# A change to a kernel

A Trainium2 kernel in raw Bass. Each change is traced through the code before it is run; then its result is given, and at the end why.

## The inputs

From the reference program:

~~~python
D_MODEL = 1024
BATCH = 1
SEQ = 512
DEPTH = 1
GRID_W = 64
CTX_LEN = 256
D_MIX = D_MODEL
ML_HEADS = 4
ML_HEAD_DIM = 128
ML_WIDTH = ML_HEADS * ML_HEAD_DIM
HG_HEADS = 4
HG_HEAD_DIM = 128
HG_WIDTH = HG_HEADS * HG_HEAD_DIM
ML_COLS = 4 * ML_WIDTH + 4 * ML_HEADS
HG_COLS = 5 * HG_WIDTH
IN_COLS = ML_COLS + HG_COLS
CONV_W = 3
D_FF = 2816
ML_CHUNK = 64
HG_CHUNK = 32
N_MOD = 6
EPS = 1e-6
F32 = jnp.float32
DEPTH_2 = 2
SB_HEADS = 4
SB_HEAD_DIM = 64
Q_BLOCK = 128
RET_HEADS = 4
RET_QK_DIM = 64
RET_V_DIM = 128
RET_CHUNK = 128
ROPE_BASE = 10000.0
POOL_GROUPS = 4
POOL_GROUP_DIM = 64
POOL_WINDOWS = (2, 4, 8, 16)
N_BRANCHES = 3
SB_W = SB_HEADS * SB_HEAD_DIM
RET_QK_W = RET_HEADS * RET_QK_DIM
RET_V_W = RET_HEADS * RET_V_DIM
POOL_W = POOL_GROUPS * POOL_GROUP_DIM
SPLITS = (SB_W, SB_W, SB_W, RET_QK_W, RET_QK_W, RET_V_W, RET_V_W, POOL_W, N_BRANCHES * D_MODEL)
D_IN = SB_W * 3 + RET_QK_W * 2 + RET_V_W * 2 + POOL_W + N_BRANCHES * D_MODEL
def setup_inputs(seed=0):
    out = dict(first_inputs(seed))
    for name, value in second_inputs(seed + 1).items():
        if name != "x":
            out[name + "_2"] = value
    return out
def setup_inputs(seed=0):
    import zlib
    import numpy as np
    out = dict(_drawn_inputs(seed))
    spreads = {}
    factors = {'mlstm_norm_w': 3.033,
     'hgrn_lb_logits': 8.0,
     'g_ffn1_2': 4.332,
     'pool_scale_2': 23.045,
     'g_ffn2_2': 38.364,
     'g_final_2': 22.72,
     'g_mix_2': 4.499}
    for name, (base, spread) in spreads.items():
        noise = np.random.default_rng([zlib.crc32(name.encode()), seed]).standard_normal(out[name].shape)
        drawn = base * np.exp(spread * noise) if base else spread * noise
        out[name] = __import__('jax').numpy.asarray(drawn.astype(out[name].dtype))
    for name, factor in factors.items():
        out[name] = (out[name] * factor).astype(out[name].dtype)
    return out
~~~

## The kernel

This version passes the check below. Parts that the changes do not touch are left out, as marked.

~~~python
from contextlib import ExitStack
import concourse.bass as bass
import numpy as np
from concourse import mybir
F32 = mybir.dt.float32
F32R = mybir.dt.float32r
U8 = mybir.dt.uint8
ALU = mybir.AluOpType
ACT = mybir.ActivationFunctionType
P = 128
D = 1024
KD = D // P
T = 512
# ... lines 14 to 17 left out
SLAB = 256
SB_HEADS, SB_DIM = 4, 64
RET_HEADS, RET_DIM = 4, 64
# ... lines 21 to 25 left out
PAD = 16
LIVE = [T - P * j for j in range(TT)]
LIVE_AT = [sum(LIVE[:j]) for j in range(TT)]
LIVE_ALL = sum(LIVE)
CT = 256
CTT = CT // P
TA = T + CT
TAT = TA // P
GRID = (T // 64, 64)
ML_HEADS, HG_HEADS = 4, 4
# ... lines 36 to 39 left out
N_MOD = 6
MOD_TILES = N_MOD * KD
MOD_W = 2 * D
# ... lines 43 to 49 stand in the diff
        ("mk", ML_W + SLAB), ("mv", 2 * ML_W + SLAB), ("mo", 3 * ML_W + SLAB)]
       + [(n, HG_AT + o + e) for n, o in (("hq", 0), ("zf", ML_W), ("zb", 2 * ML_W), ("hv", 3 * ML_W), ("hg", 4 * ML_W)) for e in (0, SLAB)])
MV_AT, GATE_AT, MO_AT, CONV_SLABS = (1, 8), 2, (5, 9), (0, 4, 6, 7)
IN1_SLABS = len(IN1)
OUT1_SLABS = D // SLAB
COL_AT, n_col = {}, 0
for name_, width_ in (("g_ffn1", 16), ("g_mix", 16), ("g_ffn2", 16), ("g_final", 8), ("pool_scale", 4), ("norm1", 8), ("norm2", 8),
# ... lines 57 to 61 left out
HG_N = 2 * HG_HEADS
HG_STEPS = 6 * 2 * HG_HEADS + HG_HEADS
MOD_AT = (2, 5, 6, 8, 10, 11, 12, 16, 17, 18, 19, 22, 24, 25, 26)
# ... lines 65 to 70 stand in the diff
uses_, ctx_uses_ = [0, 1], [0, 0]
for i_, (name_, _) in enumerate(IN1):
    p_ = (0, 1, 0, 0, 1, 0, 1, 0, 1, 0)[i_] if i_ < 10 else i_ % 2
# ... lines 74 to 98 left out
LATC = (slice(CT, TA), slice(0, T))
CTXC = (slice(0, CT), slice(T, TA))
# ... lines 101 to 142 left out
def build(nc, io):
    with ExitStack() as ctx:
        base = [(nc.sbuf_base + 63) // 64 * 64]
        def place(name, shape, dt, at=None):
            size = int(np.prod(shape[1:])) * (1 if dt == U8 else 4)
            if at is None:
                at = base[0]
                base[0] = (at + size + 63) // 64 * 64
            return nc.alloc_sbuf_tensor_at(name, shape, dt, offset=at)
        def sem(name):
            return ctx.enter_context(nc.semaphore(name))
        x = place("x", [P, KD, T], F32)
        hh = place("hh", [P, KD, T], F32R)
        hl = place("hl", [P, KD, T], F32R)
        raw_at = base[0]
        raw = [place(f"raw{b}", [P, 8, SLAB], F32) for b in range(2)]
        whi = [place(f"whi{b}", [P, 8, SLAB], F32R) for b in range(2)]
# ... lines 160 to 166 stand in the diff
        sum1 = place("sum1", [P, KD // 2, P], F32, arena + 16 * TILE)
        sum3 = place("sum3", [P, KD // 2, P], F32, arena + 17 * TILE)
        snap71 = place("snap71", [P, T], F32, arena + 18 * TILE)
        snap5 = place("snap5", [P, HALF_T], F32, arena + 19 * TILE)
        snapq = place("snapq", [P, HALF_T], F32, arena + 19 * TILE + TILE // 2)
        hid = place("hid", [P, KF, T], F32, arena + KF * TILE)
        tdiff = place("tdiff", [P, 4, KD // 2, HALF_T], F32, arena + (KF + 6) * TILE)
        ygain = place("ygain", [P, KD, T], F32, arena + (KF + 14) * TILE)
# ... lines 175 to 177 left out
        sq = [place(f"sq{b}", [P, T], F32, scratch + b * TILE) for b in range(2)]
        std = place("std", [P, T], F32, scratch + 2 * TILE)
        rstd = place("rstd", [P, T], F32, scratch + 3 * TILE)
        ident = place("ident", [P, P], F32)
# ... lines 182 to 189 left out
        silc = place("silc", [P, KD, 32], F32)
        modc = place("modc", [P, MOD_TILES, 2], F32)
        wsc = place("wsc", [P, 3, KD], F32)
# ... lines 193 to 204 left out
        ch = tile_at("ch", [P, KD, CT], 0, F32R)
        cl = tile_at("cl", [P, KD, CT], 4, F32R)
        cx = tile_at("cx", [P, KD, CT], 8)
        xn = tile_at("xn", [P, KD, T], 0)
        modrow = [place("modrow0", [P, MOD_W // 4], F32, raw_at - 4 * TILE), place("modrow1", [P, MOD_W // 4], F32, int(raw_at - 2.75 * TILE))]
# ... lines 210 to 213 left out
        GI = [tile_at(f"gi{d}", [32 * d + 4, TA], 28.0625 + 1.5 * d)[32 * d:32 * d + 4] for d in range(2)]
        GF = [tile_at(f"gf{d}", [32 * d + 4, TA], 31.0625 + 1.5 * d)[32 * d:32 * d + 4] for d in range(2)]
# ... lines 216 to 279 left out
        sp_ = tile_at("sp", [P, LIVE_ALL], 27)
# ... lines 281 to 315 left out
        pm = [ctx.enter_context(nc.psum_tensor(f"pm{b}", [P, 2, T], F32)) for b in range(2)]
        pa = [ctx.enter_context(nc.psum_tensor(f"pa{b}", [P, T], F32)) for b in range(4)]
        raw_loaded = [sem("raw_loaded0"), sem("raw_loaded1")]
# ... lines 319 to 321 left out
        pm_free = [sem("pm_free0"), sem("pm_free1")]
        sq_done, sq_added, sq_summed, std_done, rstd_done = sem("sq_done"), sem("sq_added"), sem("sq_summed"), sem("std_done"), sem("rstd_done")
        hn_done, hh_done, hl_done = sem("hn_done"), sem("hh_done"), sem("hl_done")
# ... lines 325 to 327 left out
        x_act, x_dve = sem("x_act"), sem("x_dve")
        const_loaded, const_made = sem("const_loaded"), sem("const_made")
# ... lines 330 to 337 stand in the diff
        gates_copied, gact, gstep, gtr, gcol_done = (
            sem("gates_copied"), sem("gact"), sem("gstep"), sem("gtr"), sem("gcol_done"))
# ... lines 340 to 374 left out
        def cols(name, at, n=1):
            return col[:, COL_AT[name] + at:COL_AT[name] + at + n]
        def mod_col(part, k, ctx_=0):
            return modc[:, KD * part + k, ctx_:ctx_ + 1]
# ... lines 379 to 400 left out
        def ret_scores(p, j):
            if j == 2:
                return pm[0][:, p, 0:LIVE[2]]
            bank = pa[2 * p + (j > 0)]
# ... lines 405 to 407 left out
        def conv_channels(c):
            name, at = IN1[CONV_SLABS[c]]
            return at // P
        def mod_turned_to(n):
            tiles = slice(MOD_TILES1 * n, MOD_TILES1 * n + MOD_TILES1)
            bias = cols("b_mod", MOD_TILES1 * n, MOD_TILES1).rearrange("p (g t o) -> p t g o", g=4, o=1).to_broadcast([P, 4, 4, 2])
            return modc[:, tiles, :].rearrange("p (g t) j -> p t g j", g=4), bias
        def mod_columns(bank):
            return bank[:, 0:2 * MOD_TILES1].rearrange("p (t g j) -> p t g j", t=4, j=2)
# ... lines 417 to 435 left out
        def level_keys(h, m):
            half = 2 ** m
            return by_halves(hkeys[:], TA * h, HG_HEADS * TA + half, T // (2 * half), half)
        def level_queries(h, m, c):
            half = 2 ** m
# ... lines 441 to 491 left out
        def slab_view(w, l, c0):
            return w[l].rearrange("(k p) n -> p k n", p=P)[:, :, c0:c0 + SLAB] if isinstance(c0, int) else \
                w[l].rearrange("(k p) n -> p k n", p=P)[:, :, bass.ds(c0, SLAB)]
        block = ctx.enter_context(nc.Block())
        @block.sync
        def _(sp):
            def down_loads(s1, w):
                with sp.Fori(0, KD // 2) as j:
                    for b in range(2):
                        for i in range(2):
                            sp.wait_ge(split_done, s1 + 2 * b + i - 1 + 4 * j)
                            sp.sem_inc(stick, 1)
                            sp.dma_start(raw[i][:].rearrange("p k n -> p (k n)")[:, 0:DOWN_K * P].rearrange("p (k n) -> p k n", n=P),
                                         w[b][:, :, bass.ds(2 * P * j + P * i, P)]).then_inc(raw_loaded[i], 16)
# ... lines 506 to 521 stand in the diff
                if i >= 2:
                    sp.wait_ge(split_done, 2 + i - 1)
                if name == "gate":
                    sp.dma_start(raw[i % 2][:].rearrange("p k n -> p (k n)")[:, 0:KD // 2 * P], io["w_gate"][c0]).then_inc(raw_loaded[i % 2], 16)
                else:
                    sp.dma_start(raw[i % 2][:], slab_view(io["w_in"], 0, c0)).then_inc(raw_loaded[i % 2], 16)
            for i in range(KD, MOD_LOADS):
# ... lines 529 to 532 left out
                else:
                    sp.wait_ge(mod_used, i - 2)
                b = mod_buffer(i)
                sp.dma_start(modbuf[b], wm[i % KD][:, MOD_W * (i // KD):MOD_W * (i // KD) + MOD_W]).then_inc(mod_loaded[b], 16)
                if i == 2 * KD - 1:
                    sp.wait_ge(mod_used, KD + 1)
                    sp.dma_start(raw[0][:], slab_view(io["w_out"], 0, 0)).then_inc(raw_loaded[0], 16)
            for i in range(1, OUT1_SLABS):
                if i == 1:
                    sp.wait_ge(mod_used, MOD_LOADS - 2)
                else:
                    sp.wait_ge(split_done, OUT1_AT + i - 1)
                sp.dma_start(raw[i % 2][:], slab_view(io["w_out"], 0, SLAB * i)).then_inc(raw_loaded[i % 2], 16)
# ... lines 546 to 567 left out
            def mix(l):
# ... lines 569 to 584 left out
                with sp.Fori(0, 2) as j:
                    for b in range(2):
                        sp.wait_ge(split_done, s0 + 26 + b - 1 + 2 * j)
                        sp.sem_inc(stick, 1)
                        sp.dma_start(raw[b][:], slab_view(io["w_out_2"], l, SLAB * (2 * j + b))).then_inc(raw_loaded[b], 16)
# ... lines 590 to 594 left out
            for k0, k1, scaled in ((0, 4, (2, 1)), (4, 6, (3, 2)), (6, 8, (5, 2))):
                for e in range(2):
                    sp.wait_ge(out_copied[e], scaled[e])
                if k0 == 0:
                    sp.wait_ge(out_copied[2], 1)
                sp.dma_start(ov[:, :, P * k0:P * k1], oy[:, :, P * k0:P * k1]).then_inc(out_stored, 16)
# ... lines 601 to 608 left out
            return n
        @block.gpsimd
        def _(pool):
# ... lines 612 to 617 stand in the diff
            def split(idx, b, loaded, n=8 * SLAB):
                pool.wait_ge(raw_loaded[b], 16 * loaded)
                pool.wait_ge(slab_used, idx - 1)
                pool.sem_inc(tick, 1)
                r, h, o = (a[b][:].rearrange("p k n -> p (k n)")[:, 0:n] for a in (raw, whi, wlo))
# ... lines 623 to 628 left out
            def seven_split(b, loaded, g):
                pool.wait_ge(raw_loaded[b], 16 * loaded)
# ... lines 631 to 639 left out
                for o, src, c in ((W_A11, weight_part(b, 0, 0), ACT_A11), (W_S1, sum1[:], ACT_S1), (W_A12, weight_part(b, 0, 1), ACT_A12), (W_A22, weight_part(b, 1, 1), ACT_A22)):
                    pool.wait_ge(st_act, event(N_ACT, g, c))
                    pool.sem_inc(tick, 1)
                    nc.gpsimd.tensor_tensor(operand(wlo, o), src, operand(whi, o).bitcast(F32), ALU.subtract).then_inc(st_pool, 1)
# ... lines 644 to 672 left out
            def mix(l):
# ... lines 674 to 680 left out
                    split(s0 + 12 + 4 * j, 0, n0 + 2 + 2 * j)
                    split(s0 + 13 + 4 * j, 1, n1 + 4 + 4 * j)
                with pool.Fori(0, 2) as j:
# ... lines 684 to 691 stand in the diff
                pool.wait_ge(first_split, 2 * len(FIRST_PIECES))
                pool.sem_inc(hi_done, 1)
                pool.sem_inc(split_done, 1)
            for i, (name, _) in enumerate(IN1):
# ... lines 696 to 698 left out
                if i == 1:
                    pool.wait_ge(mod_used, KD)
                    nc.gpsimd.memset(mv[:, :, :, HEAD_DIM:], 1.0).then_inc(mv_ones, 1)
                split(2 + i, i % 2, i // 2 + 1, KD // 2 * P if name == "gate" else 8 * SLAB)
            def split_parts(idx, b, loaded):
                pool.wait_ge(raw_loaded[b], 16 * loaded)
# ... lines 705 to 718 left out
            def factor(h, m):
# ... lines 720 to 726 left out
                to = factors(h, m) if m < LEVELS else lend[:, :, h, :]
                nc.gpsimd.tensor_tensor(to, two[:, :, :, 0], two[:, :, :, 1], ALU.mult).then_inc(hd_made, 1)
            def keys(n):
                h, m = hg_level(n)
                half = 2 ** m
# ... lines 732 to 769 left out
            def hidden_low(q, j):
                pool.wait_ge(hidden_done, 2 + 2 * j)
                pool.sem_inc(tick, 1)
                at = slice(2 * j, 2 * j + 2) if isinstance(j, int) else bass.ds(2 * j, 2)
# ... lines 774 to 802 left out
        def act_squares(act, n, src, W):
            for k in range(KD):
                if 8 * n + k >= 2:
                    act.wait_ge(sq_added, 8 * n + k - 1)
                nc.scalar.activation(sq[k % 2][:, 0:W], src[:, k, :], ACT.Square).then_inc(sq_done, 1)
        def act_high(k, gain):
            at = bass.ds(k, 1)
            nc.scalar.activation(hh[:, at, :], x[:, at, :], ACT.Copy, scale=col[:, bass.ds(gain + k, 1)]).then_inc(hh_done, 1)
# ... lines 811 to 820 left out
        def act_root(act, n, W=T, rstd=rstd):
            nc.scalar.preload_act_table_set("natural_log_exp_and_others")
            act.wait_ge(sq_summed, n + 1)
            nc.scalar.activation(rstd[:, 0:W], pa[0][:, 0:W], ACT.Ln, bias=eps[:], scale=1.0 / D).then_inc(std_done, 1)
            act.wait_ge(std_done, n + 1)
            nc.scalar.activation(rstd[:, 0:W], rstd[:, 0:W], ACT.Exp, scale=-0.5).then_inc(rstd_done, 1)
# ... lines 827 to 834 stand in the diff
                act.wait_ge(ho_ready, h + 1)
                nc.scalar.activation(head_sq(h), bank, ACT.Square).then_inc(t_sq, 1)
            def head_root(h, bank):
                act.wait_ge(t_ss, h + 1)
                nc.scalar.activation(head_sq(h), bank, ACT.Ln, bias=eps[:], scale=1.0 / HEAD_DIM).then_inc(t_std, 1)
                act.wait_ge(t_std, 2 * h + 1)
                nc.scalar.activation(bank, head_sq(h), ACT.Exp, scale=-0.5).then_inc(t_std, 1)
            def head_high(h):
                act.wait_ge(t_step, h + 1)
# ... lines 844 to 874 stand in the diff
                    nc.scalar.activation(lat, pm[p][:].rearrange("p a (b c) -> p (a b) c", b=2), ACT.Copy).then_inc(pm_free[p], 1)
                    nc.scalar.activation(ctx_, pa[p][:].rearrange("p (b c) -> p b c", b=2), ACT.Copy).then_inc(ctx_free[p], 1)
                def values(i, e):
# ... lines 878 to 880 left out
                    nc.scalar.activation(mv[:, 0:TT, hs, 0:HEAD_DIM], pm[p][:].rearrange("p a (b h c) -> p (a b) h c", b=2, h=2), ACT.Copy).then_inc(
                        pm_free[p], 1)
                    nc.scalar.activation(mv[:, TT:TAT, hs, 0:HEAD_DIM], pa[p][:].rearrange("p (b h c) -> p b h c", b=2, h=2), ACT.Copy).then_inc(
                        ctx_free[p], 1)
                def centre(c):
# ... lines 886 to 890 left out
                    for t, ctx_ in ((0, False), (0, True), (1, True), (1, False)) if is_k else ((0, False), (1, False)):
                        src, dst = (pa[p][:, CT * t:CT * t + CT], cacc[t][:, T:TA]) if ctx_ else (pm[p][:, t, :], cacc[t][:, 0:T])
                        nc.scalar.activation(dst, src, ACT.Copy, scale=cols("ml_conv", 8 * 4 + conv_channels(c) + t)).then_inc(ml_centre, 1)
                def conv_out(c):
                    i = CONV_SLABS[c]
                    dst, w = (mk, TA) if IN1[i][0] == "mk" else (mq, T)
                    act.wait_ge(conv_step, CONV_AT[c + 1])
                    for t in range(2):
                        nc.scalar.activation(dst[:, conv_channels(c) % 4 + t, :], cacc[t][:, 0:w], ACT.Silu).then_inc(conv_silu, 1)
# ... lines 900 to 909 left out
                for g in range(4):
                    d, rows = g // 2, slice(32 * g, 32 * g + 4)
                    dst = (GI, GF)[g % 2][d]
# ... lines 913 to 930 left out
                for d in range(2):
                    act.wait_ge(gtr, d + 1)
                    turned, ends = pa[2 + d][:, 0:TAT * ML_HEADS], pa[2 + d][:, TAT * ML_HEADS:(TAT + TT) * ML_HEADS]
# ... lines 934 to 969 left out
                def scaled(h):
# ... lines 971 to 1024 left out
                for i in range(10, IN1_SLABS):
# ... lines 1026 to 1035 left out
                    elif name in ("hq", "hg"):
                        dst = hq if name == "hq" else hg
# ... lines 1038 to 1049 left out
                def blocks(n):
# ... lines 1051 to 1054 left out
                    for g in range(P // w):
                        rows, c = slice(w * g, w * g + w), slice(w * (g ^ 1), w * (g ^ 1) + w)
# ... lines 1057 to 1423 left out
        def dve_square(v, n, i, done, start=False, W=T):
# ... lines 1425 to 1436 left out
        def dve_down(v, n, s1, add, low=None):
# ... lines 1438 to 1457 left out
        def _(v):
# ... lines 1459 to 1596 left out
            def hgrn():
# ... lines 1598 to 1600 left out
                for d in range(2):
                    for e in range(2):
# ... lines 1603 to 1606 left out
                        for h in (2 * e, 2 * e + 1):
# ... lines 1608 to 1610 left out
                            for c in range(CTT):
                                at = T + P * c
                                to, f = (ctmp[:, P * c:P * c + P - 1][:, ::-1], hf[0][:, h, at + 1:at + P][:, ::-1]) if d == 0 else (
# ... lines 1614 to 1619 left out
                            at = P if d == 0 else P - 1
# ... lines 1621 to 1653 left out
                def queries(n):
                    h, m = hg_level(n)
                    half = 2 ** m
# ... lines 1657 to 1664 left out
                def states(n):
                    h, d = n // 2, n % 2
                    _, b, _, fifth = hg_set(n)
                    to = st[h % 2][d]
# ... lines 1669 to 1683 left out
                def mod_rest(r):
                    v.wait_ge(mod_turned, r + 2)
                    to, bias = mod_turned_to(r + 1)
# ... lines 1687 to 1711 left out
                nc.vector.scalar_tensor_tensor(wsc[:, 2, :], modc[:, KD * 4:KD * 5, 0], 1.0, cols("norm2", 0, KD), ALU.add, ALU.mult).then_inc(mod_added, 1)
# ... lines 1713 to 1723 left out
                head_norm(3, out_bank1(3))
                hgrn_low(3)
# ... lines 1726 to 1732 stand in the diff
                        if k:
                            v.wait_ge(sq_added, m)
# ... lines 1735 to 1758 stand in the diff
                                v.wait_ge(hl_done, KD * n + k - 1)
# ... lines 1760 to 1768 stand in the diff
                for i in range(OUT1_SLABS):
                    p = i % 2
                    for t in range(2):
# ... lines 1772 to 1778 left out
                        if k == KD - 1:
                            for e, done in ((0, x_mixed), (1, pm_free[p])):
                                part = slice(T // 2 * e, T // 2 * e + T // 2)
                                nc.vector.scalar_tensor_tensor(x[:, k, part], pm[p][:, t, part], mod_col(2, k), x[:, k, part], ALU.mult, ALU.add).then_inc(done, 1)
                            continue
                        nc.vector.scalar_tensor_tensor(x[:, k, :], pm[p][:, t, :], mod_col(2, k), x[:, k, :], ALU.mult, ALU.add).then_inc(
# ... lines 1785 to 1812 left out
                def up_conv(q, j):
                    for b in range(2):
                        c0 = CONV1 + 16 * b + 32 * j
                        for e, tap in enumerate(t_ for t_ in range(9) if t_ != 4):
                            for i in range(2):
                                src, at = tap_views(image(up_bank(q, b, i)), tap)
                                dst = image(gated[q][b][:, i, :])[:, at[0], at[1]]
# ... lines 1820 to 1859 left out
            def ffn(l, f):
# ... lines 1861 to 1865 left out
                def half(k, t):
# ... lines 1867 to 1887 left out
                def product(j):
                    v.wait_ge(pm_free[1], u0 + 1 + j)
                    v.wait_ge(usilu_done, q + 1 + j)
                    at = slice(2 * j, 2 * j + 2) if isinstance(j, int) else bass.ds(2 * j, 2)
# ... lines 1892 to 2017 left out
            def mix(l):
# ... lines 2019 to 2045 left out
                def rotate(i, parts=(0, 1)):
                    dst = (q_r, k_r)[i]
# ... lines 2048 to 2058 left out
                lo, hi = slice(0, 64), slice(64, 128)
                W = PAD + T
# ... lines 2061 to 2146 left out
                def decayed(h):
                    m, p = RET_HEADS * l + h, h % 2
                    for n_, j in enumerate(RET_ORDER):
# ... lines 2150 to 2152 left out
                        done = nc.vector.tensor_tensor(aret[p][:, LIVE_AT[j]:LIVE_AT[j] + LIVE[j]], ret_scores(p, j), decay[:, h, 0:LIVE[j]], ALU.mult)
# ... lines 2154 to 2193 left out
                BRANCH_FIRST = [r[0] + 2, r[1] + 3]
                def merge(j):
                    p, done = (0, BRANCH_FIRST) if isinstance(j, int) and j == 0 else (1, [r[0] + 3 + 3 * j, r[1] + 2 + 3 * j])
# ... lines 2197 to 2241 left out
                v.sem_inc(hn_done, KD)
# ... lines 2243 to 2247 left out
            nc.tensor.matmul(out, wh, ah, start=start, stop=False)
            nc.tensor.matmul(out, wh, al, start=False, stop=False)
            return nc.tensor.matmul(out, wl, ah, start=False, stop=stop)
# ... lines 2251 to 2257 stand in the diff
                pe.wait_ge(sq_added, 8 * n + KD)
                nc.tensor.matmul(pa[0][:, 0:W], ones[:], std[:, 0:W], start=True, stop=True).then_inc(sq_summed, 1)
            def two_norms():
                pe.wait_ge(sq_added, 8 * NORMS1 + KD)
                nc.tensor.matmul(pa[1][:], epsm[:], std[:], start=True, stop=False)
                nc.tensor.matmul(pa[1][:], ones[:], std2[:], start=False, stop=True).then_inc(sq_summed, 1)
                nc.tensor.matmul(pa[0][:], ones[:], std[:], start=True, stop=True).then_inc(sq_summed, 1)
            def slab_first(b, use, nh, slab):
                pe.wait_ge(hi_done, slab - 1)
                for k in range(KD):
                    pe.wait_ge(hl_done, 8 * nh + k + 1)
                    for i in range(2):
                        for src in (hh, hl):
                            nc.tensor.matmul(pm[use][:, i, :], whi[b][:, k, P * i:P * i + P], src[:, k, :], start=k == 0 and src is hh, stop=False)
                pe.wait_ge(split_done, slab + 1)
                for i in range(2):
# ... lines 2274 to 2281 stand in the diff
                    for i in range(2):
                        nc.tensor.matmul(pm[0][:, i, :], whi[0][:, k, P * i:P * i + P], hh[:, k, :], start=k == 0, stop=False)
                    pe.wait_ge(first_split, 2 * piece + 2)
                    for i in range(2):
                        nc.tensor.matmul(pm[0][:, i, :], wlo[0][:, k, P * i:P * i + P], hh[:, k, :], start=False, stop=False)
                    pe.wait_ge(hl_done, k + 1)
                    for i in range(2):
                        last = nc.tensor.matmul(pm[0][:, i, :], whi[0][:, k, P * i:P * i + P], hl[:, k, :], start=False, stop=k == KD - 1)
                return last
# ... lines 2291 to 2315 left out
            def turned(k):
# ... lines 2317 to 2464 left out
            def in1(i, between=None):
# ... lines 2466 to 2480 left out
                elif name in ("mv", "hv"):
# ... lines 2482 to 2486 left out
                        between()
                    pe.wait_ge(hl_done, 2 * KD)
# ... lines 2489 to 2495 stand in the diff
                        last = slab_t(b, hh, hl, p, KD, between)
                    if name in ("mk", "zf", "zb"):
                        pe.wait_ge(hl_done, 2 * KD)
                        last = context_t(b, p, between)
                last.then_inc(slab_used, 1)
            def modulation(first_, end):
# ... lines 2502 to 2519 stand in the diff
                    last = nc.tensor.matmul(bank[:, 8 * t:8 * t + 8].rearrange("p (g j) -> p g j", g=4), row[:, P * t:P * t + P], which, start=True, stop=True)
                last.then_inc(mod_turned, 1)
            def head_sum(h, bank):
                pe.wait_ge(t_sq, h + 1)
                nc.tensor.matmul(bank, ones[:], head_sq(h), start=True, stop=True).then_inc(t_ss, 1)
            def mlstm():
                def gate_columns(part):
# ... lines 2527 to 2529 left out
                    for d in range(2):
                        rows = slice(32 * d, 32 * d + 4)
                        pe.wait_ge(gstep, 6 * d + 6)
                        for t in range(TAT):
                            at = LATC[d].start + P * t if t < TT else CTXC[d].start + P * (t - TT)
# ... lines 2535 to 2542 left out
                def scores(s):
# ... lines 2544 to 2546 left out
                    at = T + P * i if i < 2 else P * (i - 2)
# ... lines 2548 to 2555 left out
                def turned(h):
# ... lines 2557 to 2742 left out
            def first():
                def idle(n):
                    for _ in range(n):
                        nc.tensor.matmul(pm[0][:, 0, 0:P], ident[:], ident[:], start=True, stop=True)
                def square_sum(n, acc, w):
                    pe.wait_ge(sq_added, KD * n + KD)
# ... lines 2749 to 2763 stand in the diff
                for i in range(11, IN1_SLABS):
                    in1(i)
                hgrn()
# ... lines 2767 to 2843 left out
            def mix(l):
# ... lines 2845 to 2864 left out
                for h in range(SB_HEADS):
# ... lines 2866 to 2871 left out
                    for j in range(TT):
                        k, q, rows = (k_sw, q_sw, op) if j in (1, 2) else (k_sb, q_sb, hp)
# ... lines 2874 to 2993 left out
    half = RET_DIM // 2
# ... lines 2995 to 3003 left out
    for at in (0, 32):
# ... lines 3005 to 3020 left out
    for at in range(0, P, 32):
        gate[:, at:at + ML_HEADS] = g["mlstm_gate_b"][0].reshape(4, ML_HEADS)
    rows = [g["g_ffn1_2"], g["g_mix_2"], g["g_ffn2_2"], g["g_final_2"], g["pool_scale_2"], g["norm1_w"], g["norm2_w"], g["final_norm_w"],
            np.stack([g["c"][0].reshape(KD, P), g["c_ctx"].reshape(KD, P)], 1), g["mlstm_norm_w"], g["hgrn_norm_w"], g["hgrn_lb_logits"],
            g["b_mod"], g["mlstm_conv_w"], g["ffn_conv_w"], gate]
# ... lines 3026 to 3030 left out
    arrays, io = {}, {}
# ... lines 3032 to 3040 left out
        io[name] = nc.dram_tensor("in_" + name, a.shape, mybir.dt.from_np(a.dtype), kind="ExternalInput").ap()
# ... lines 3042 to 3045 left out
~~~

## The check

Each version is built for the chip and then run in the instruction-level simulator with its race detector on. The run must end, and the outputs must be finite and agree with the reference within bounds. A version can fail by a data race, a semaphore race, a deadlock, NaN or inf, wrong values, a read of memory that it has not written, or a refusal by the build. The simulator fills memory that was never written with NaN and refuses most reads of bytes that still belong to an earlier tile. The race detector takes semaphore waits and drains, with what follows from them, as order. Queue order serves between TensorE's matmuls and transposes, except in the row-tile case below; on another engine it does not order a compute instruction's write after an earlier compute instruction's read, whatever the distance. It also counts as data races, when nothing orders them, two engines on one PSUM bank and 32-partition quadrant, reads included; two matmuls from different row tiles of one tiling mode into one bank and quadrant; and two Pool instructions in which different Q7 cores both read or both write the same 16 partitions, the cores being counted from each operand's start partition. A wait on an engine's compute instruction covers its earlier compute instructions. Most reads of SBUF or PSUM bytes last written under another tensor's name are refused, padding included.

## Change 1, to the kernel above

~~~diff
--- before.py
+++ after.py
@@ -43,7 +43,8 @@
 MOD_PARTS = N_MOD * D // MOD_W
 MOD_TILES1 = 2 * KD
 MOD_LOADS = MOD_PARTS * KD
-MOD_GROUP = (0, 0, 0, 0, 1, 1, 2, 3)
+MOD_GROUP = (0, 0, 0, 0, 0, 0, 1, 1, 2, 2, 2, 2, 2, 2, 3, 3)
+FIRST_GROUP, FIRST_K = 1, 4
 FIRST_PIECES = ((0, 1), (1, 2), (2, 4), (4, 6), (6, 8))
 LEVELS = 7
 IN1 = ([("mq", 0), ("mv", 2 * ML_W), ("gate", 0), ("gate", 1), ("mq", SLAB), ("mo", 3 * ML_W), ("mk", ML_W),
@@ -65,6 +66,8 @@
 HG_SLOTS = LEVELS * HG_HEADS
 HG_PAIRS = HG_SLOTS // 2
 DIAG_SLOT = (None, None, 8, 10)
+def mod_arrivals(b):
+    return 16 * (MOD_GROUP.count(b) + (b == FIRST_GROUP))
 def mod_buffer(i):
     return 0 if i == KD else 1 + (i - KD - 1) % 3
 IN1_P, IN1_USE, IN1_CTX = [], [], []
@@ -160,7 +163,7 @@
         wlo = [place(f"wlo{b}", [P, 8, SLAB], F32R) for b in range(2)]
         arena = base[0]
         TILE = 4 * T
-        modraw = [place(f"modraw{k}", [P, MOD_W], F32, arena + (12 + 4 * k) * TILE if k < 7 else raw_at - 8 * TILE) for k in range(KD)]
+        modraw = [place(f"modraw{k}", [P, MOD_W], F32, arena + (12 + 4 * k) * TILE if k < 7 else raw_at + 12 * TILE) for k in range(KD)]
         uh = place("uh", [P, KF, T], F32R)
         ul = place("ul", [P, KF, T], F32R)
         tsets = place("tsets", [P, 4, KD // 2, 2, HALF_T], F32R, arena)
@@ -330,8 +333,9 @@
         x_loaded, ctx_loaded = sem("x_loaded"), sem("ctx_loaded")
         xn_done, first_split = sem("xn_done"), sem("first_split")
         mod_row, mod_turned = sem("mod_row"), sem("mod_turned")
-        mod_loaded, mod_used, mod_in, mod_done, lb_step, lb_exp = (
-            [sem(f"mod_loaded{k}") for k in range(KD // 2)], sem("mod_used"), sem("mod_in"), sem("mod_done"), sem("lb_step"), sem("lb_exp"))
+        full_made = sem("full_made")
+        mod_loaded, mod_used, mod_step, mod_done, lb_step, lb_exp = (
+            [sem(f"mod_loaded{k}") for k in range(KD // 2)], sem("mod_used"), sem("mod_step"), sem("mod_done"), sem("lb_step"), sem("lb_exp"))
         ctx_free = [sem("ctx_free0"), sem("ctx_free1")]
         ml_centre, conv_step, conv_silu = (
             sem("ml_centre"), sem("conv_step"), sem("conv_silu"))
@@ -506,16 +510,22 @@
             for dst, name in ((col, "cols"), (ident, "c_ident")):
                 sp.dma_start(dst[:], io[name]).then_inc(const_loaded, 16)
             sp.dma_start(x[:].rearrange("p k t -> p (k t)"), io["xT"]).then_inc(x_loaded, 16)
+            wm = io["w_mod"][0].rearrange("(k p) n -> k p n", p=P)
+            def mod_columns_of(half, k):
+                for_half = [a.rearrange("p (e h c) -> p h e c", e=2, h=2)[:, half] for a in (modraw[k][:], wm[k][:, 0:MOD_W])]
+                sp.dma_start(*for_half).then_inc(mod_loaded[MOD_GROUP[KD * half + k]], 16)
+            first_w = raw[0][:].rearrange("p k n -> p (k n)")
+            for k in range(KD):
+                if k == KD - 2:
+                    sp.dma_start(first_w[:, 0:FIRST_K * SLAB], io["w_first"][:, 0:FIRST_K * SLAB]).then_inc(mod_loaded[FIRST_GROUP], 16)
+                mod_columns_of(0, k)
             sp.dma_start(cx[:].rearrange("p k t -> p (k t)"), io["ctxT"]).then_inc(ctx_loaded, 16)
-            wm = io["w_mod"][0].rearrange("(k p) n -> k p n", p=P)
             for k in range(KD):
-                sp.dma_start(modraw[k][:], wm[k][:, 0:MOD_W]).then_inc(mod_loaded[MOD_GROUP[k]], 16)
-            sp.dma_start(raw[0][:].rearrange("p k n -> p (k n)"), io["w_first"]).then_inc(raw_loaded[0], 16)
+                mod_columns_of(1, k)
+            sp.dma_start(first_w[:, FIRST_K * SLAB:], io["w_first"][:, FIRST_K * SLAB:]).then_inc(raw_loaded[0], 16)
             for i, (name, c0) in enumerate(IN1):
                 if i == 0:
                     continue
-                if i == 1:
-                    sp.wait_ge(raw_loaded[0], 16)
                 if i == 2:
                     for dst, const in ((bsel, "c_bsel"), (mlmask, "c_mlmask")):
                         sp.dma_start(dst[:], io[const]).then_inc(masks_loaded, 16)
@@ -612,6 +622,7 @@
             nc.gpsimd.memset(ones[:], 1.0).then_inc(const_made, 1)
             nc.gpsimd.memset(eps[:], EPS).then_inc(const_made, 1)
             nc.gpsimd.memset(silc[:], 0.0).then_inc(const_made, 1)
+            nc.gpsimd.memset(modrow[0][:], 0.0).then_inc(const_made, 1)
             nc.gpsimd.memset(zrow[:], 0.0).then_inc(const_made, 1)
             pool.sem_inc(split_done, 2)
             pool.sem_inc(slab_used, 2)
@@ -684,8 +695,10 @@
                     split(s0 + 26 + 2 * j, 0, n0 + 9 + j)
                     split(s0 + 27 + 2 * j, 1, n1 + 17 + j)
             def split_first():
-                pool.wait_ge(raw_loaded[0], 16)
+                pool.wait_ge(mod_loaded[FIRST_GROUP], mod_arrivals(FIRST_GROUP))
                 for i, (k0, k1) in enumerate(FIRST_PIECES):
+                    if k0 == FIRST_K:
+                        pool.wait_ge(raw_loaded[0], 16)
                     nc.gpsimd.tensor_scalar(whi[0][:, k0:k1, :], raw[0][:, k0:k1, :], 1.0, 1.0, ALU.mult, ALU.mult).then_inc(first_split, 1)
                     pool.wait_ge(first_split, 2 * i + 1)
                     nc.gpsimd.tensor_tensor(wlo[0][:, k0:k1, :], raw[0][:, k0:k1, :], whi[0][:, k0:k1, :].bitcast(F32), ALU.subtract).then_inc(first_split, 1)
@@ -827,8 +840,8 @@
         @block.scalar
         def _(act):
             act.wait_ge(const_loaded, 16 * 2)
-            act.wait_ge(const_made, 3)
-            nc.scalar.activation(silc[:, :, 0:2], cols("c", 0, 16).rearrange("p (k j) -> p k j", j=2), ACT.Silu).then_inc(mod_in, 1)
+            act.wait_ge(const_made, 4)
+            nc.scalar.activation(silc[:, :, 0:2], cols("c", 0, 16).rearrange("p (k j) -> p k j", j=2), ACT.Silu).then_inc(mod_step, 1)
             act.wait_ge(lb_step, 3)
             nc.scalar.activation(lbe[:], lbe[:], ACT.Exp).then_inc(lb_exp, 1)
             def head_square(h, bank):
@@ -844,31 +857,47 @@
                 nc.scalar.activation(yh_h[:, h, 0:T], hq[:, h, :], ACT.Copy).then_inc(t_hi, 1)
             def first():
                 nc.scalar.preload_act_table_set("natural_log_exp_and_others")
-                for n, (src, loaded, w) in enumerate(((x, x_loaded, T), (cx, ctx_loaded, CT))):
+                def squares(n):
+                    src, loaded, w = ((x, x_loaded, T), (cx, ctx_loaded, CT))[n]
                     act.wait_ge(loaded, 16)
                     for k in range(KD):
                         m = KD * n + k
                         if m >= 4:
                             act.wait_ge(sq_added, m - 3)
                         nc.scalar.activation(sqs[m % 4][:, 0:w], src[:, k, :], ACT.Square).then_inc(sq_done, 1)
-                for n, (acc, w) in enumerate(((std, T), (rstd, CT))):
+                def roots(n):
+                    acc, w = ((std, T), (rstd, CT))[n]
                     act.wait_ge(sq_summed, n + 1)
                     nc.scalar.activation(acc[:, 0:w], pa[n][:, 0:w], ACT.Ln, bias=eps[:], scale=1.0 / D).then_inc(std_done, 1)
                     act.wait_ge(std_done, n + 1)
                     nc.scalar.activation(pa[n][:, 0:w], acc[:, 0:w], ACT.Exp, scale=-0.5).then_inc(rstd_done, 1)
-                act.wait_ge(mod_used, KD)
-                nc.scalar.activation(modrow[0][:], pm[1][:, 0, :], ACT.Copy).then_inc(mod_row, 1)
-                act.wait_ge(mod_done, 3)
-                for n, (src, hi, w) in enumerate(((xn, hh, T), (cx, ch, CT))):
-                    act.wait_ge(xn_done, KD * n + KD)
-                    if n:
-                        act.wait_ge(hn_done, KD // 2)
-                    for k in range(KD):
+                def highs(n, k0, k1):
+                    src, hi, w = ((xn, hh, T), (cx, ch, CT))[n]
+                    for k in range(k0, k1):
+                        act.wait_ge(xn_done, KD * n + k + 1)
                         nc.scalar.activation(hi[:, k, :], src[:, k, :], ACT.Identity, bias=mod_col(0, k, n), scale=wsc[:, n, k:k + 1]).then_inc(hh_done, 1)
                         if k % 2:
                             if KD * n + k >= 2:
                                 act.wait_ge(hl_done, KD * n + k - 1)
-                            nc.scalar.activation(pa[3][:, 0:w], src[:, k, :], ACT.Identity, bias=mod_col(0, k, n), scale=wsc[:, n, k:k + 1]).then_inc(xn_done, 1)
+                            nc.scalar.activation(pa[3][:, 0:w], src[:, k, :], ACT.Identity, bias=mod_col(0, k, n), scale=wsc[:, n, k:k + 1]).then_inc(full_made, 1)
+                squares(0)
+                roots(0)
+                act.wait_ge(mod_step, 2)
+                for g in (0, 2):
+                    rows = slice(32 * g, 32 * g + 32)
+                    nc.scalar.activation(modrow[0][rows, :], pm[1][rows, 0, :], ACT.Copy).then_inc(mod_step, 1)
+                act.wait_ge(mod_done, 3)
+                highs(0, 0, FIRST_K)
+                squares(1)
+                act.wait_ge(mod_used, KD)
+                for g in (1, 3):
+                    rows = slice(32 * g, 32 * g + 32)
+                    nc.scalar.activation(modrow[0][rows, :], pm[1][rows, 0, :], ACT.Copy).then_inc(mod_step if g == 1 else mod_row, 1)
+                roots(1)
+                act.wait_ge(mod_done, 6)
+                highs(0, FIRST_K, KD)
+                act.wait_ge(hn_done, KD // 2)
+                highs(1, 0, KD)
                 def tokens(i, lat, ctx_):
                     p = IN1_P[i]
                     act.wait_ge(slab_used, 2 + i + 1)
@@ -1726,7 +1755,8 @@
                 v.wait_ge(mod_added, MOD_PARTS)
             def first():
                 lower_bounds()
-                for n, (acc, w) in enumerate(((std, T), (rstd, CT))):
+                def square_sums(n):
+                    acc, w = ((std, T), (rstd, CT))[n]
                     for k in range(KD):
                         m = KD * n + k
                         v.wait_ge(sq_done, m + 1)
@@ -1735,24 +1765,26 @@
                             nc.vector.tensor_tensor(acc[:, 0:w], acc[:, 0:w], sqs[m % 4][:, 0:w], ALU.add).then_inc(sq_added, 1)
                         else:
                             nc.vector.tensor_copy(acc[:, 0:w], sqs[m % 4][:, 0:w]).then_inc(sq_added, 1)
-                for n, (src, dst, w) in enumerate(((x, xn, T), (cx, cx, CT))):
+                def normalized(n, k0, k1):
+                    src, dst, w = ((x, xn, T), (cx, cx, CT))[n]
                     v.wait_ge(rstd_done, n + 1)
-                    for k in range(KD):
+                    for k in range(k0, k1):
                         nc.vector.tensor_tensor(dst[:, k, :], src[:, k, :], pa[n][:, 0:w], ALU.mult).then_inc(xn_done, 1)
-                v.wait_ge(mod_turned, 1)
-                to, bias = mod_turned_to(0)
-                turned = mod_columns(pm[1][:, 1, :])
-                raised = pm[1][:, 1, 4 * MOD_TILES1:5 * MOD_TILES1]
-                nc.vector.tensor_tensor(raised.rearrange("p (j g t) -> p t g j", g=2, t=4), turned[:, :, 2:4, :], bias[:, :, 2:4, :], ALU.add).then_inc(mod_done, 1)
-                nc.vector.tensor_tensor(to[:, :, 0:2, :], turned[:, :, 0:2, :], bias[:, :, 0:2, :], ALU.add).then_inc(mod_done, 1)
-                v.wait_ge(mod_done, 2)
-                gain = cols("norm1", 0, KD).rearrange("p (o k) -> p o k", o=1).to_broadcast([P, 2, KD])
-                nc.vector.scalar_tensor_tensor(wsc[:, 0:2, :], raised.rearrange("p (j k) -> p j k", j=2), 1.0, gain, ALU.add, ALU.mult).then_inc(mod_done, 1)
-                v.wait_ge(mod_done, 3)
-                v.sem_inc(pm_free[1], 1)
-                for n, (src, hi, lo, w) in enumerate(((xn, hh, hl, T), (cx, ch, cl, CT))):
-                    v.wait_ge(xn_done, KD * n + KD)
-                    for k in range(KD):
+                def mod_columns_made(half):
+                    to, bias = mod_turned_to(0)
+                    turned = mod_columns(pm[1][:, 1, :])
+                    raised = pm[1][:, 1, 4 * MOD_TILES1:5 * MOD_TILES1]
+                    at, scaled, ks = slice(half, half + 1), slice(2 + half, 3 + half), slice(FIRST_K * half, FIRST_K * half + FIRST_K)
+                    nc.vector.tensor_tensor(raised.rearrange("p (j g t) -> p t g j", g=2, t=4)[:, :, at, :], turned[:, :, scaled, :], bias[:, :, scaled, :], ALU.add).then_inc(mod_done, 1)
+                    nc.vector.tensor_tensor(to[:, :, at, :], turned[:, :, at, :], bias[:, :, at, :], ALU.add).then_inc(mod_done, 1)
+                    v.wait_ge(mod_done, 3 * half + 2)
+                    gain = cols("norm1", 0, KD).rearrange("p (o k) -> p o k", o=1)[:, :, ks].to_broadcast([P, 2, FIRST_K])
+                    nc.vector.scalar_tensor_tensor(wsc[:, 0:2, ks], raised.rearrange("p (j k) -> p j k", j=2)[:, :, ks], 1.0, gain, ALU.add, ALU.mult).then_inc(mod_done, 1)
+                    v.wait_ge(mod_done, 3 * half + 3)
+                def lows(n, k0, k1):
+                    src, hi, lo, w = ((xn, hh, hl, T), (cx, ch, cl, CT))[n]
+                    v.wait_ge(xn_done, KD * n + k1)
+                    for k in range(k0, k1):
                         full = pa[2 + k % 2][:, 0:w]
                         if k % 2 == 0:
                             if KD * n + k >= 2:
@@ -1760,9 +1792,22 @@
                             nc.vector.tensor_scalar(full, src[:, k, :], wsc[:, n, k:k + 1], mod_col(0, k, n), ALU.mult, ALU.add).then_inc(hn_done, 1)
                             v.wait_ge(hn_done, KD // 2 * n + k // 2 + 1)
                         else:
-                            v.wait_ge(xn_done, 2 * KD + KD // 2 * n + k // 2 + 1)
+                            v.wait_ge(full_made, KD // 2 * n + k // 2 + 1)
                         v.wait_ge(hh_done, KD * n + k + 1)
                         nc.vector.tensor_tensor(lo[:, k, :], full, hi[:, k, :].bitcast(F32), ALU.subtract).then_inc(hl_done, 1)
+                square_sums(0)
+                normalized(0, 0, FIRST_K)
+                v.wait_ge(mod_step, 5)
+                mod_columns_made(0)
+                lows(0, 0, FIRST_K)
+                normalized(0, FIRST_K, KD)
+                square_sums(1)
+                v.wait_ge(mod_turned, 1)
+                mod_columns_made(1)
+                v.sem_inc(pm_free[1], 1)
+                lows(0, FIRST_K, KD)
+                normalized(1, 0, KD)
+                lows(1, 0, KD)
                 v.sem_inc(hn_done, KD)
                 mlstm()
                 hgrn()
@@ -2251,7 +2296,7 @@
         @block.tensor
         def _(pe):
             pe.wait_ge(const_loaded, 16 * 2)
-            pe.wait_ge(const_made, 4)
+            pe.wait_ge(const_made, 5)
             def norm(n, W=T):
                 if n:
                     pe.wait_ge(std_done, n)
@@ -2274,8 +2319,8 @@
                     for k in range(KD):
                         last = nc.tensor.matmul(pm[use][:, i, :], wlo[b][:, k, P * i:P * i + P], hh[:, k, :], start=False, stop=k == KD - 1)
                 return last
-            def slab_opening():
-                for k in range(KD):
+            def slab_opening(a, b):
+                for k in range(a, b):
                     piece = [k0 <= k < k1 for k0, k1 in FIRST_PIECES].index(True)
                     pe.wait_ge(first_split, 2 * piece + 1)
                     pe.wait_ge(hh_done, k + 1)
@@ -2489,7 +2534,7 @@
                     last = context_tok(b, p)
                 else:
                     if i == 0:
-                        last = slab_opening()
+                        last = slab_opening(FIRST_K, KD)
                     elif i == GATE_AT + 2:
                         last = slab_late(b, p, 2 + i + 1)
                     else:
@@ -2502,18 +2547,29 @@
                 for i in range(first_, end):
                     k = i % KD
                     if i < KD:
-                        pe.wait_ge(mod_loaded[MOD_GROUP[k]], 16 * MOD_GROUP.count(MOD_GROUP[k]))
+                        pe.wait_ge(mod_loaded[MOD_GROUP[KD + k]], mod_arrivals(MOD_GROUP[KD + k]))
                         src, out = modraw[k][:], pm[1][:, 0, :]
                     else:
                         b = mod_buffer(i)
-                        pe.wait_ge(mod_loaded[b], 16 * (MOD_GROUP.count(b) + sum(mod_buffer(j) == b for j in range(KD, i + 1))))
+                        pe.wait_ge(mod_loaded[b], mod_arrivals(b) + 16 * sum(mod_buffer(j) == b for j in range(KD, i + 1)))
                         src, out = modbuf[b], pm[0][:, 1, :]
                         if k == 0 and i > KD:
                             pe.wait_ge(mod_added, i // KD - 1)
-                    for g in range(4):
+                    for g in range(4) if i >= KD else (1, 3):
                         last = nc.tensor.matmul(out[32 * g:32 * g + 32, :], silc[:, k, :], src[:, T * g:T * g + T], start=k == 0, stop=k == KD - 1)
                     last.then_inc(mod_used, 1)
                     yield
+            def modulation_half():
+                for k in range(KD):
+                    pe.wait_ge(mod_loaded[MOD_GROUP[k]], mod_arrivals(MOD_GROUP[k]))
+                    for g in (0, 2):
+                        last = nc.tensor.matmul(pm[1][32 * g:32 * g + 32, 0, :], silc[:, k, :], modraw[k][:, T * g:T * g + T], start=k == 0, stop=k == KD - 1)
+                last.then_inc(mod_step, 1)
+            def half_turn(half, bank, done):
+                which = ident[:].rearrange("p (g c) -> p g c", g=4)[:, half::2, 0:2]
+                for t in range(4):
+                    last = nc.tensor.matmul(bank[:, 8 * t:8 * t + 8].rearrange("p (g j) -> p g j", g=4)[:, half::2, :], modrow[0][:, P * t:P * t + P], which, start=True, stop=True)
+                last.then_inc(done, 1)
             def mod_turn(row, bank):
                 which = ident[:].rearrange("p (g c) -> p g c", g=4)[:, :, 0:2]
                 for t in range(4):
@@ -2749,15 +2805,19 @@
                     nc.tensor.matmul(pa[n][:, 0:w], ones[:], acc[:, 0:w], start=True, stop=True).then_inc(sq_summed, 1)
                 square_sum(0, std, T)
                 idle(8)
-                pe.wait_ge(mod_in, 1)
+                pe.wait_ge(mod_step, 1)
+                modulation_half()
+                idle(4)
+                pe.wait_ge(mod_step, 4)
+                half_turn(0, pm[1][:, 1, :], mod_step)
+                idle(5)
+                slab_opening(0, FIRST_K)
                 for k, _ in enumerate(modulation(0, KD)):
-                    if k == 3:
+                    if k == 5:
                         square_sum(1, rstd, CT)
-                    if k == 6:
-                        idle(4)
+                pe.wait_ge(mod_step, 6)
                 pe.wait_ge(mod_row, 1)
-                mod_turn(modrow[0], pm[1][:, 1, :])
-                idle(5)
+                half_turn(1, pm[1][:, 1, :], mod_turned)
                 for i in range(4):
                     in1(i)
                 mlstm()
~~~

### Trace

1. Hunks, in the diff's order.
- `MOD_GROUP` gets 16 entries; new `FIRST_GROUP, FIRST_K = 1, 4` and `mod_arrivals`.
- `modraw[7]` moves to `raw_at + 12 * TILE`.
- New semaphore `full_made`; `mod_in` becomes `mod_step`.
- SP: `w_mod` is loaded in column halves, `w_first` in two pieces; the wait `raw_loaded[0], 16` at `i == 1` goes.
- Pool: memset of `modrow[0]`; `split_first` waits in two places.
- ACT: `const_made` 4; `first()` is split into `squares`, `roots`, `highs`; copies go per quadrant.
- DVE: `square_sums`, `normalized`, `mod_columns_made`, `lows` in a new order.
- PE: `const_made` 5, `slab_opening(a, b)`, `modulation_half`, `half_turn`; idles move.

2. Placement. `TILE` is 2048 bytes and each `raw`/`whi` buffer is 8·256·4 = 8192 bytes, 4 tiles. From `raw_at`: raw0 0–4, raw1 4–8, whi0 8–12, whi1 12–16. `modraw[7]` (2048·4 = 8192 bytes) covers exactly `whi[1]`. Can Pool overwrite it before PE has read it? The first printed use of buffer 1 is `split(3, 1, 1)` at `i == 1`, behind `pool.wait_ge(mod_used, KD)`, and the eighth increment sits on the last matmul reading `modraw[7]`. That split covers n = 2048 elements, the whole buffer; its body is left out. `hl` spans `raw_at` −8 to 0 tiles, so `hl[:, 0:4]` is now free for `lows(0, 0, 4)`. `modrow0` at −4 tiles is `hl[:, 4]`, which DVE writes only after `v.wait_ge(mod_turned, 1)`.

3. DMA counts. Half 0, k 0–5 go to semaphore 0: 96. Half 0, k 6–7 plus the first `w_first` piece go to semaphore 1: 16·(2+1) = 48. Half 1, k 0–5 go to semaphore 2: 96; k 6–7 to semaphore 3: 32. The Trainium skill, "DMA: Bandwidth & Descriptors", warns that a partial count on a shared semaphore can be met early; every wait here uses the full `mod_arrivals`. Later `modbuf` waits add 16 per load on the same base, and those loads are issued after SP's `split_done` waits in the `IN1` loop. `raw_loaded[0]` gets 16 from the second piece, awaited at `k0 == 4`, piece (4, 6). The next `raw[0]` load (i = 2) waits for `split_done` 3, which is the initial 2 plus the increment after `first_split` 10.

4. The removed SP wait. It ordered the `raw[1]` load and the mask loads only behind a DMA into `raw[0]`, a different buffer with a different semaphore. No engine access was ordered by it.

5. Columns. `(e h c)` with c = 512 puts half h at columns 512h and 1024 + 512h: half 0 is g = 0, 2 and half 1 is g = 1, 3. These match `modulation_half` (0, 2) and `modulation` (1, 3), so no unloaded column of `modraw` is read. `which[:, half::2, 0:2]` selects the rows 32g + j for the same g and writes column 8t + 2g + j. `turned` g = half is the shift for k = 4·half + t, and g = 2 + half the scale. `raised` has index 8j + 4·half + t, read back as `[:, :, ks]` with ks = 4·half..4·half + 4. The indices agree for both halves.

6. `modrow[0]` at `half_turn(0)`. The stationary operand reads all 128 partitions, while ACT has copied only rows 0–31 and 64–95. Would NaN times zero enter? The memset under the same name zeroes the rest. It is the fourth `const_made` increment: ACT waits for 4 before its copies and PE for 5. The copies for g = 1, 3 overwrite those zeros after `act.wait_ge(mod_used, KD)`, a PE increment later than `half_turn(0)`.

7. `mod_step` in sequence: 1 Silu, 2 `modulation_half` (PE waited for 1), 3 and 4 the ACT copies (ACT waited for 2), 5 `half_turn(0)` (PE waited for 4), 6 the g = 1 copy. Could DVE's wait for 5 be met by the sixth increment in place of the fifth? ACT issues it after `mod_done` 3, which DVE produces after that wait. One chain, each value with one source.

8. PSUM. The Trainium skill, "PSUM — Partial Sum Buffer", has a first matmul clear bits over its bank and written quadrants, leaving the data, and forbids two engines on one bank and quadrant.
- `pm[1][:, 0]`: the g = 1, 3 groups use their own quadrants and start after PE's wait for 4; ACT reads them after `mod_used` 8.
- `pm[1][:, 1]`: DVE reads and writes it for half 0; `half_turn(1)` follows `mod_step` 6, which follows `mod_done` 3. All its matmuls have `start=True, stop=True`, so nothing accumulates.
- `pm[0]`: the group stays open from `slab_opening(0, 4)` to `slab_opening(4, 8)`. `idle` writes `pm[0][:, 0, 0:P]` with `start=True`, but `idle(8)`, `idle(4)` and `idle(5)` all come before the opening and both later idles are removed. Between the halves PE writes only `pm[1]` and `pa[1]`. The head of `in1` is left out.
- `pa[3]`: ACT writes at k = 1, then k = 3 after `hl_done` 2, k = 5 after 4, k = 7 after 6, and n = 1, k = 1 after 8. DVE reads after `full_made` 1, 2, …, 8.
- `pa[0]` is read by `normalized(0, 4, 8)` with no other engine on it since `roots(0)`.
- `pm_free[1]` rises after `mod_done` 6, downstream of `mod_turned` and so of ACT's copies.

9. Progress. DVE reaches `mod_step` 5 needing only `rstd_done` 1. `highs(0, 0, 4)` needs `xn_done` 1–4 and `hl_done` 2, which `lows(0, 0, 4)` supplies in step. `squares(1)` at m = 8 waits for `sq_added` 5, and at m = 15 for 12, delivered by `square_sums(1)` after `normalized(0, 4, 8)`. PE waits for `sq_added` 16 after k = 5 of `modulation`; ACT's wait for `mod_used` 8 comes after `squares(1)`, so no cycle forms. `roots(1)` needs `sq_summed` 2. `mod_done` 6 needs `mod_turned` 1, which needs `mod_step` 6 and `mod_row` 1, both issued before ACT waits for 6.

10. Aliases of `xn` (tiles 0–8) with `ch` (0–4) and `cl` (4–8). `highs(1)` waits for `hn_done` 4, the DVE read of `xn[:, 6]`; that instruction follows DVE's waits on `hh_done` 6 and `full_made` 3, covering ACT's reads up to k = 5. `cl[:, 0]` is written after `hh_done` 9, covering all ACT reads of `xn`. The half 1 writes to `wsc[:, 0:2, 4:8]` and `modc` tiles 4–7 are disjoint from what `highs(0, 0, 4)` reads. `cx` is normalised in place after `rstd_done` 2, downstream of the squares.

11. Left out: the placement of `sqs`, now written by `squares(1)` after `hh[:, 0:4]` and while `hl[:, 0:4]` is produced; any later wait on `xn_done` (total 16, formerly 24), `mod_done` or `const_made`; the semaphore total with one added.

12. Weighing. Counts, columns and bank orders all close on printed lines. The riskiest new access is `half_turn(1)` writing the bank DVE used for half 0, closed by `pe.wait_ge(mod_step, 6)`; next is `modraw[7]` under `whi[1]`, closed by `pool.wait_ge(mod_used, KD)`. The remaining risk lies in the omitted lines of step 11. The forecast is a pass.

Verdict before the run: it passes the check (chance of passing: 70 in 100).

### Result

The version passed the check. It also gave the right result on a Trainium2 chip.

## Why change 1 passed

A near version failed with a data race:

~~~text
PsumBankConflict: PSUM bank conflict (core 0): PE WRITE(pm1) and the earlier PE WRITE(pm1) both use PSUM bank 3, partitions 0-31, and nothing orders them: the earlier instruction is PE instruction #30 and engine PE is only synchronized with PE instructions through #25. PSUM collision: two Tensor Engine matmuls from different row tiles (stationary operands at SBUF partitions 0 and 64, tiling mode 32x128) write the same PSUM bank quadrant (partitions 0-127 and 0-127) without ordering. The PE array runs different row tiles of one tiling mode concurrently; on trn2 this is NRT error 1004 (PSUM_COLLISION) at 4 or more fp32 columns per matmul and silently wrong sums at 1-2 columns.
[cut]
~~~

From that version to this one:

~~~diff
--- before.py
+++ after.py
@@ -623,4 +623,5 @@
             nc.gpsimd.memset(eps[:], EPS).then_inc(const_made, 1)
             nc.gpsimd.memset(silc[:], 0.0).then_inc(const_made, 1)
+            nc.gpsimd.memset(modrow[0][:], 0.0).then_inc(const_made, 1)
             nc.gpsimd.memset(zrow[:], 0.0).then_inc(const_made, 1)
             pool.sem_inc(split_done, 2)
@@ -840,5 +841,5 @@
         def _(act):
             act.wait_ge(const_loaded, 16 * 2)
-            act.wait_ge(const_made, 3)
+            act.wait_ge(const_made, 4)
             nc.scalar.activation(silc[:, :, 0:2], cols("c", 0, 16).rearrange("p (k j) -> p k j", j=2), ACT.Silu).then_inc(mod_step, 1)
             act.wait_ge(lb_step, 3)
@@ -2296,5 +2297,5 @@
         def _(pe):
             pe.wait_ge(const_loaded, 16 * 2)
-            pe.wait_ge(const_made, 4)
+            pe.wait_ge(const_made, 5)
             def norm(n, W=T):
                 if n:
@@ -2565,9 +2566,8 @@
                         last = nc.tensor.matmul(pm[1][32 * g:32 * g + 32, 0, :], silc[:, k, :], modraw[k][:, T * g:T * g + T], start=k == 0, stop=k == KD - 1)
                 last.then_inc(mod_step, 1)
-            def half_turn(groups, bank, done):
+            def half_turn(half, bank, done):
+                which = ident[:].rearrange("p (g c) -> p g c", g=4)[:, half::2, 0:2]
                 for t in range(4):
-                    for g in groups:
-                        rows = slice(32 * g, 32 * g + 32)
-                        last = nc.tensor.matmul(bank[:, 8 * t + 2 * g:8 * t + 2 * g + 2], modrow[0][rows, P * t:P * t + P], ident[rows, 32 * g:32 * g + 2], start=True, stop=True)
+                    last = nc.tensor.matmul(bank[:, 8 * t:8 * t + 8].rearrange("p (g j) -> p g j", g=4)[:, half::2, :], modrow[0][:, P * t:P * t + P], which, start=True, stop=True)
                 last.then_inc(done, 1)
             def mod_turn(row, bank):
@@ -2810,5 +2810,5 @@
                 idle(4)
                 pe.wait_ge(mod_step, 4)
-                half_turn((0, 2), pm[1][:, 1, :], mod_step)
+                half_turn(0, pm[1][:, 1, :], mod_step)
                 idle(5)
                 slab_opening(0, FIRST_K)
@@ -2818,5 +2818,5 @@
                 pe.wait_ge(mod_step, 6)
                 pe.wait_ge(mod_row, 1)
-                half_turn((1, 3), pm[1][:, 1, :], mod_turned)
+                half_turn(1, pm[1][:, 1, :], mod_turned)
                 for i in range(4):
                     in1(i)
~~~

The most fragile place was `half_turn`, which turns half of `modrow[0]` into columns of `pm[1][:, 1, :]`. The near version sliced `modrow[0][rows, ...]` with 32 rows per g, so groups (0, 2) started at partitions 0 and 64, the two row tiles the message names. Both wrote partitions 0–127 of one bank with only queue order between them. The Trainium skill, "PSUM — Partial Sum Buffer", states that different row tiles must not write one bank at the same time and that software has to order them; the message agrees and gives error 1004 or silently wrong sums. At 2 columns per matmul the silent case is likely on a chip (not run).

The passing version contracts over all 128 partitions: `modrow[0][:, P * t:P * t + P]` against `ident[...][:, half::2, 0:2]`. There is one row tile, so TensorE queue order serves. The unchanged `mod_turn` is protected by the same whole-partition form.

That form reads rows 32–63 and 96–127 before ACT has copied them. `nc.gpsimd.memset(modrow[0][:], 0.0)` writes them under the same name. It is the fourth `const_made` increment, so ACT's wait for 4 orders its copies after it, and PE's wait for 5 also keeps `zrow` covered.

The trace in hindsight. Step 6 decided the case: the 128-partition stationary operand, the memset, and the waits for 4 and 5. Step 8 checked `half_turn` against DVE but never asked about row tiles between its own matmuls, the fault the near version shows; step 6 noted the full-partition read, but only for NaN. Steps 2, 8 and 11 rested on left-out lines: the body of `split`, the head of `in1`, the placement of `sqs`, later waits on `xn_done`, and the semaphore total. The pass settles these for the build and the race detector; the chip run separately gave the right result.

To carry over. When a matmul is split to handle part of its contraction rows, check the start partition of each stationary operand: different row tiles of one tiling mode writing one PSUM bank and quadrant are not ordered by the TensorE queue. If the full 128 partitions are read instead, check who writes the unused rows first, under that name.
